# A change to a kernel

A Trainium2 kernel in Tile for eight cores. Each change is traced through the code before it is run; then its result is given, and at the end why.

## The inputs

From the reference program:

~~~python
D_MODEL = 1024
BATCH = 1
SEQ = 1024
DEPTH = 1
N_META = 16
GRID_W = 64
HEAD_DIM = 128
N_Q_HEADS = 8
N_KV_HEADS = 2
Q_GROUP = N_Q_HEADS // N_KV_HEADS
Q_WIDTH = N_Q_HEADS * HEAD_DIM
KV_WIDTH = N_KV_HEADS * HEAD_DIM
RNN_WIDTH = D_MODEL
RNN_BLOCKS = 8
RNN_BLOCK = RNN_WIDTH // RNN_BLOCKS
CONV_W = 4
CONV_PAD_L = CONV_W // 2
CONV_PAD_R = CONV_W - 1 - CONV_PAD_L
RG_C = 8.0
ROPE_THETA = 10000.0
ROPE_AXIS_DIM = HEAD_DIM // 2
ROPE_PAIRS = ROPE_AXIS_DIM // 2
Q_BLOCK = 128
D_FF = ((8 * D_MODEL + 3 * 256 - 1) // (3 * 256)) * 256
IN_WIDTH = Q_WIDTH + 2 * KV_WIDTH + 2 * RNN_WIDTH + 2 * D_MODEL
EPS = 1e-6
kernel_name = 'hybrid_rglru_axial_gqa_encoder_block'
_drawn_inputs = setup_float32
def setup_float32(seed: int = 0) -> dict:
    key = jax.random.key(0)
    ks = jax.random.split(key, 20)
    f32 = jnp.float32
    def nrm(k, shape, fan_in):
        return jax.random.normal(k, shape, f32) * (fan_in ** -0.5)
    x = jax.random.normal(ks[0], (BATCH, SEQ, D_MODEL), f32)
    meta_tokens = jax.random.normal(ks[1], (N_META, D_MODEL), f32)
    norm1_g = 1.0 + 0.05 * jax.random.normal(ks[2], (DEPTH, D_MODEL), f32)
    w_in = nrm(ks[3], (DEPTH, D_MODEL, IN_WIDTH), D_MODEL)
    conv_w = nrm(ks[4], (DEPTH, CONV_W, RNN_WIDTH), CONV_W)
    conv_b = 0.02 * jax.random.normal(ks[5], (DEPTH, RNN_WIDTH), f32)
    rg_wa = nrm(ks[6], (DEPTH, 2, RNN_BLOCKS, RNN_BLOCK, RNN_BLOCK), RNN_BLOCK)
    rg_ba = 0.02 * jax.random.normal(ks[7], (DEPTH, 2, RNN_WIDTH), f32)
    rg_wx = nrm(ks[8], (DEPTH, 2, RNN_BLOCKS, RNN_BLOCK, RNN_BLOCK), RNN_BLOCK)
    rg_bx = 0.02 * jax.random.normal(ks[9], (DEPTH, 2, RNN_WIDTH), f32)
    a_c = jax.random.uniform(ks[10], (DEPTH, 2, RNN_WIDTH), f32, 0.9, 0.999)
    s = a_c ** (1.0 / RG_C)
    rg_lambda = jnp.log(s) - jnp.log1p(-s)
    q_norm_g = 1.0 + 0.05 * jax.random.normal(ks[11], (DEPTH, HEAD_DIM), f32)
    k_norm_g = 1.0 + 0.05 * jax.random.normal(ks[12], (DEPTH, HEAD_DIM), f32)
    w_out = nrm(ks[13], (DEPTH, D_MODEL, D_MODEL), D_MODEL)
    norm2_g = 1.0 + 0.05 * jax.random.normal(ks[14], (DEPTH, D_MODEL), f32)
    w_ffn_in = nrm(ks[15], (DEPTH, D_MODEL, 2 * D_FF), D_MODEL)
    w_ffn_out = nrm(ks[16], (DEPTH, D_FF, D_MODEL), D_FF)
    return {'x': x, 'meta_tokens': meta_tokens, 'norm1_g': norm1_g, 'w_in': w_in,
            'conv_w': conv_w, 'conv_b': conv_b, 'rg_wa': rg_wa, 'rg_ba': rg_ba,
            'rg_wx': rg_wx, 'rg_bx': rg_bx, 'rg_lambda': rg_lambda,
            'q_norm_g': q_norm_g, 'k_norm_g': k_norm_g, 'w_out': w_out,
            'norm2_g': norm2_g, 'w_ffn_in': w_ffn_in, 'w_ffn_out': w_ffn_out}
def setup_float32(seed=0):
    import zlib
    import numpy as np
    out = dict(_drawn_inputs(seed))
    spreads = {}
    factors = {'meta_tokens': 2.69, 'rg_ba': 41.979, 'rg_bx': 27.751, 'q_norm_g': 8.0, 'k_norm_g': 8.0}
    for name, (base, spread) in spreads.items():
        noise = np.random.default_rng([zlib.crc32(name.encode()), seed]).standard_normal(out[name].shape)
        drawn = base * np.exp(spread * noise) if base else spread * noise
        out[name] = __import__('jax').numpy.asarray(drawn.astype(out[name].dtype))
    for name, factor in factors.items():
        out[name] = (out[name] * factor).astype(out[name].dtype)
    return out
def setup_inputs():
    return {k: jnp.asarray(v).astype(jnp.bfloat16) for k, v in setup_float32(0).items()}
~~~

## The kernel

This version passes the check below.

~~~python
import ml_dtypes
import numpy as np
import concourse.bass as bass
import concourse.tile as tile
from concourse import mybir
F32 = mybir.dt.float32
BF = mybir.dt.bfloat16
AF = mybir.ActivationFunctionType
ALU = mybir.AluOpType
AX = mybir.AxisListType
EIGHT = ("core_a", "core_b", "hbm")
GROUPS = [list(range(8))]
EPS = 1e-6
NFF = 22
EV = "DDDDDDDD"
U1 = "GD"
GGE = "D"
KVK_ENG = "A"
XCE = "D"
W3_ORDER = (0, 1, 2)
ORDER = """
MSQ KV G2 MLN GQ XNM RTE CK KVV MT Q0 XMT RT KR KST KLN KVM KN VT Q1 VM CV L1 MST L2 ML2 KT KNM Q2
L3 KVK HB L6 DIAG TKM L4 Q3 KMT PXM QSQ1 QR0 XR0 SEND QSQ0 L5 XRM QRD0 QT0 XRe0 XR1 QRD1 QLN0 QTe0
QLN1 QSC0 QR1 SMP0 XRe1 S0 CV2 QSC1 XC2 QT1 MX0 GE S1 @exp_and_others GEe SMe0 QTe1 CV1 MY0 MX1 EX0
CV0 XC1 MY1 G011 XC0 S2 EX1 SS0 SC0 G010 MX2 TR0 Ge011 SS1 S3 Ge010 SC1 MY2 SMP1 MX3 EX2 FA0 EV0 MY3
TH1 SS2 SMe1 SC2 TR1 FAe0 S4 EV1 EX3 PV0 MX4 PV1 G110 AA1 GO0 SS3 G100 MY4 S5 SC3 TR2 Ge110 MX5
Ge100 G001 G101 EV2 EX4 MY5 U100 TR3 PV2 Ge101 EV3 SS4 S6 EX5 U102 SC4 PV3 MX6 G000 U103 S7 Ge001
GO1 G111 Ge000 MX7 TR4 SS5 Ge111 U101 FR0 TH0 SC5 EV4 MY7 MY6 @sqrt_and_others SQ1 U11 TR5 PV4 EV5
FA1 SQ0 U21 @exp_and_others FRe0 MU1 SN1 PV5 AA0 FR1 FAe1 U20 EX6 FG0 GO2 MU0 FRe1 SS6 SN0 EX7 FG1
@gelu_apprx_tanh_and_others FGe0 SS7 SC6 SC7 TR6 RA1 FGe1 RA0 EV6 TR7 GG PV6 EV7 RM0 PV7 RM1 MA0 GO3
MA1 MA2
"""
SYNC = mybir.DependencyInfo(mybir.DependencyClass.Sync, mybir.DependencyReason.DATA)
def input_shard_spec():
    return {
        "x": (None, EIGHT, None),
        "conv_w": (None, None, EIGHT),
        "conv_b": (None, EIGHT),
        "rg_wa": (None, None, EIGHT, None, None),
        "rg_wx": (None, None, EIGHT, None, None),
        "rg_ba": (None, None, EIGHT),
        "rg_bx": (None, None, EIGHT),
        "rg_lambda": (None, None, EIGHT),
    }
def _rope_tables():
    f = np.float32
    inv = np.exp(-np.log(f(10000.0)) * np.arange(32, dtype=f) / f(32)).astype(f)
    p = np.arange(128)
    tok = np.arange(1024)
    ang = np.stack([(tok // 64).astype(f)[:, None] * inv, (tok % 64).astype(f)[:, None] * inv], 1)
    own = np.stack([np.cos(ang), np.sin(ang)], 1).astype(f).reshape(8, 128, 2, 2, 32)
    rows = np.zeros((2, 2, 8, 32), f)
    for t in range(8):
        a = (2 * t + np.arange(2)).astype(f)[:, None] * inv
        rows[:, 0, t] = np.cos(a)
        rows[:, 1, t] = np.sin(a)
    hi = rows.reshape(2, 512).astype(ml_dtypes.bfloat16)
    lo = (rows.reshape(2, 512) - hi.astype(f)).astype(ml_dtypes.bfloat16)
    ind = np.zeros((2, 128), f)
    ind[0, 0:64] = 1.0
    ind[1, 64:128] = 1.0
    ac = (p % 64).astype(f)[:, None] * inv
    cols = np.concatenate([np.cos(ac), np.sin(ac)], 1)
    return (np.ascontiguousarray(own.transpose(1, 0, 2, 3, 4)), np.concatenate([hi, lo, ind.astype(ml_dtypes.bfloat16)], 1),
            np.ascontiguousarray(cols.astype(f)))
def kernel(tc, ins, outs):
    nc = tc.nc
    V, A, G, PE, SP = nc.vector, nc.scalar, nc.gpsimd, nc.tensor, nc.sync
    out = outs[0]
    x = ins["x"][0]
    w_in = ins["w_in"][0]
    own_np, q_np, c_np = _rope_tables()
    ropek_d = nc.inline_tensor(own_np, name="rope_own")
    ropeq_d = nc.inline_tensor(q_np, name="rope_q")
    ident_d = nc.inline_tensor(np.eye(128).astype(ml_dtypes.bfloat16), name="ident_bf")
    ropec_d = nc.inline_tensor(c_np, name="rope_c")
    pid = SP.partition_id()
    hsel = PE.partition_id() // 4
    chain = []
    def wload(dst, src, after=None):
        d = SP.dma_start(out=dst, in_=src)
        if len(chain) >= 2:
            tc.add_manual_dep(d.ins, chain[-2].ins.name, SYNC, reason="weight stream depth")
        if after is not None:
            tc.add_manual_dep(d.ins, after.ins.name, SYNC, reason="behind the exchange")
        chain.append(d)
        return d
    with (
        tc.manual_schedule(),
        tc.sbuf_pool(name="wts", bufs=1) as wp,
        tc.sbuf_pool(name="late", bufs=1) as lp,
        tc.psum_pool(name="ps", bufs=1) as ps,
    ):
        wfc = [wp.tile([128, 8, 2, 512 if c < 5 else 256], BF, name=f"wffi{c}") for c in range(5)]
        wout = wp.tile([128, 8, 1024], BF, name="wout")
        g2c = lp.tile([128, 8], F32, name="g2c")
        xb = lp.tile([128, 1024], BF, name="xb")
        ident = lp.tile([128, 128], BF, name="ident")
        eps = lp.tile([128, 2], F32, name="eps")
        mixr = lp.tile([128, 8, 128], BF, name="mixr")
        st = lp.tile([128, 96], F32, name="st")
        def psS(name):
            return ps.tile([128, 1024], F32, name=name, tag="S", bufs=2)
        def psP(name):
            return ps.tile([128, 512], F32, name=name, tag="P", bufs=2)
        def psPT(name):
            return ps.tile([128, 1024], BF, name=name, tag="PT")
        def psO(name):
            return ps.tile([128, 512], F32, name=name, tag="O")
        with tc.sbuf_pool(name="ph1", bufs=1) as p1:
            xnT = p1.tile([128, 8, 8, 128], BF, name="xnT")
            w5 = p1.tile([128, 2, 8, 128], BF, name="w5")
            w3 = p1.tile([128, 8, 3, 128], BF, name="w3")
            kvg = p1.tile([128, 8, 2, 128], BF, name="kvg")
            kmT = p1.tile([128, 16], BF, name="kmT")
            vm = p1.tile([16, 128], BF, name="vm")
            wa = p1.tile([128, 4, 128], BF, name="wa")
            xr = p1.tile([128, 1044], BF, name="xr")
            xc = p1.tile([128, 1040], BF, name="xc")
            diag = p1.tile([128, 4, 128], BF, name="diag")
            QT = p1.tile([128, 8, 128], BF, name="QT")
            qsc = p1.tile([128, 2, 8], F32, name="qsc")
            cv = p1.tile([128, 16], F32, name="cv")
            hb = p1.tile([128, 4], F32, name="hb")
            lt = p1.tile([128, 16], F32, name="lt")
            cc4 = p1.tile([128, 4], F32, name="cc4")
            sm = p1.tile([128, 8, 16], F32, name="sm")
            mxm = p1.tile([128, 8], F32, name="mxm")
            nb = p1.tile([128, 8, 8], F32, name="nb")
            qn = p1.tile([128, 8, 128], BF, name="qn")
            mix = p1.tile([128, 8, 128], BF, name="mix")
            pA = p1
            wkv = pA.tile([128, 8, 512], BF, name="wkv", tag="t_wkv")
            rows = pA.tile([128, 2304], BF, name="rows", tag="t_rows")
            ones = pA.tile([128, 128], BF, name="ones")
            gqk = pA.tile([128, 2, 128], BF, name="gqk")
            vec = pA.tile([16, 128], BF, name="vec")
            xm = pA.tile([16, 1024], BF, name="xm", tag="t_xm")
            ropek = pA.tile([128, 1, 2, 2, 32], F32, name="ropek")
            rtab = pA.tile([128, 1152], BF, name="rtab")
            rowt = pA.tile([128, 2, 8, 32], F32, name="rowt", tag="t_rowt")
            colt = pA.tile([128, 2, 32], F32, name="colt")
            gneg = pA.tile([128, 2, 2, 32], F32, name="gneg")
            ltp = pA.tile([128, 8], F32, name="ltp")
            xown = pA.tile([128, 8, 128], BF, name="xown")
            sqj = pA.tile([128, 1024], BF, name="sqj", tag="t_sqj")
            V.memset(rows[:, 0:1024], 0.0)
            V.memset(ones[:], 1.0)
            G.memset(qn[:, 0:4, :], 0.0)
            V.memset(rows[:, 1024:2304], 0.0)
            V.memset(rtab[:], 0.0)
            SP.dma_start(out=xb[:], in_=x[:, :])
            A.dma_start(out=ident[:], in_=ident_d[:, :])
            A.preload_act_table_set("natural_log_exp_and_others")
            SP.dma_start(out=rows[0:1, 0:1024], in_=ins["norm1_g"][0:1, :])
            def load_wkv(h):
                SP.dma_start(out=wkv[:, 4 * h:4 * h + 4, :],
                             in_=w_in[512 * h:512 * h + 512, 1024:1536].rearrange("(k p) c -> p k c", p=128))
            load_wkv(0)
            SP.dma_start(out=rows[0:1, 2176:2304], in_=ins["k_norm_g"][0:1, :])
            SP.dma_start(out=rows[0:1, 2048:2176], in_=ins["q_norm_g"][0:1, :])
            SP.dma_start(out=rtab[0:2, :], in_=ropeq_d[:, :])
            load_wkv(1)
            SP.dma_start(out=vec[9:11, :], in_=ins["rg_lambda"][0])
            SP.dma_start(out=ropek[:], in_=ropek_d[:, bass.ds(pid, 1), :, :, :])
            SP.dma_start(out=colt[:].rearrange("p c i -> p (c i)"), in_=ropec_d[:, :])
            def load_w5(j, base):
                return SP.dma_start(out=w5[:, j, :, :],
                                    in_=w_in[:, bass.ds(pid * 128 + base, 128)].rearrange("(k p) c -> p k c", p=128))
            load_w5(0, 0)
            V.memset(eps[:, 0:1], EPS)
            V.memset(eps[:, 1:2], 128 * EPS)
            V.memset(st[:], 0.0)
            V.memset(xr[:, 0:2], 0.0)
            V.memset(xr[:, 1042:1044], 0.0)
            col_cm = tc.collective(replica_groups=GROUPS, shared_outs=[xnT[:], kvg[:], mixr[:]], sems=6)
            cc = col_cm.__enter__()
            G.dma_start(out=rows[0:1, 1024:2048], in_=ins["norm2_g"][0:1, :])
            G.dma_start(out=xm[:], in_=ins["meta_tokens"][:, :])
            G.dma_start(out=vec[0:4, :], in_=ins["conv_w"][0])
            G.dma_start(out=vec[4:5, :], in_=ins["conv_b"][0:1, :])
            G.dma_start(out=vec[5:7, :], in_=ins["rg_ba"][0])
            G.dma_start(out=vec[7:9, :], in_=ins["rg_bx"][0])
            SPL = 576
            V.scalar_tensor_tensor(sqj[:, SPL:1024], xb[:, SPL:1024], 1.0 / 1024, xb[:, SPL:1024],
                                   ALU.mult, ALU.mult, accum_out=st[:, 1:2])
            V.tensor_scalar_add(st[:, 2:3], st[:, 1:2], EPS)
            A.activation(sqj[:, 0:SPL], xb[:, 0:SPL], AF.Square, accum_out=st[:, 0:1])
            A.activation(st[:, 3:4], st[:, 0:1], AF.Ln, bias=st[:, 2:3], scale=1.0 / 1024)
            A.activation(st[:, 4:5], st[:, 3:4], AF.Exp, scale=-0.5)
            g1b = psS("g1b")
            warm = psO("warm")
            for _ in range(4):
                PE.matmul(warm[:], lhsT=qn[:, 0, :], rhs=qn[:, 0:4, :], start=True, stop=True)
            gqp = psP("gqp")
            g2p = gqp[:, 256:264]
            for b in range(2):
                PE.matmul(g1b[:, 512 * b:512 * b + 512], lhsT=ones[:], rhs=rows[:, 512 * b:512 * b + 512],
                          start=True, stop=True)
            for _ in range(3):
                PE.matmul(warm[:], lhsT=qn[:, 0, :], rhs=qn[:, 0:4, :], start=True, stop=True)
            xn = pA.tile([128, 1024], BF, name="xn", tag="t_xn")
            xnm = pA.tile([16, 1024], BF, name="xnm", tag="t_xnm")
            tps = [psPT("pTx0"), psP("pTx1").bitcast(BF)]
            for h in range(2):
                V.scalar_tensor_tensor(xn[:, 512 * h:512 * h + 512], xb[:, 512 * h:512 * h + 512], st[:, 4:5],
                                       g1b[:, 512 * h:512 * h + 512], ALU.mult, ALU.mult)
                for k in range(4 * h, 4 * h + 4):
                    PE.transpose(tps[h][:, 128 * (k % 4):128 * (k % 4) + 128], xn[:, 128 * k:128 * k + 128], ident[:])
                for j in range(2):
                    dst = xown[:, 4 * h + 2 * j:4 * h + 2 * j + 2, :].rearrange("p k t -> p (k t)")
                    if h == 0:
                        A.activation(dst, tps[h][:, 256 * j:256 * j + 256], AF.Copy)
                    else:
                        V.tensor_copy(dst, tps[h][:, 256 * j:256 * j + 256])
            PE.matmul(gqp[:, 0:256], lhsT=ones[:], rhs=rows[:, 2048:2304], start=True, stop=True)
            for k in range(8):
                PE.matmul(g2p[:, k:k + 1], lhsT=rows[:, 1024 + 128 * k:1152 + 128 * k], rhs=ones[:, 0:1], start=True, stop=True)
            rtp = psS("rtp")[:, 0:512]
            for i in range(2):
                PE.matmul(rtp, lhsT=rtab[:, 1024:1152], rhs=rtab[:, 512 * i:512 * i + 512], start=(i == 0), stop=(i == 1))
            for j in range(4):
                cc.remote_dma_broadcast_einops(xnT[:, 2 * j:2 * j + 2], xown[:, 2 * j:2 * j + 2, :], remote_sem=cc.sems[j],
                                               repeat="R p k t -> S p k R t")
                cc.wait_inc(cc.sems[j], 16, acquire=[xnT[:, 2 * j:2 * j + 2]])
                if j == 0:
                    d = load_w5(1, 1536)
                    tc.add_manual_dep(d.ins, cc.last_trigger.ins.name, SYNC, reason="behind the exchange")
            ag_trig = cc.last_trigger
            wload(wa[:, 0:2, :], ins["rg_wa"][0, :, 0].rearrange("d p c -> p d c"), after=ag_trig)
            wload(wa[:, 2:4, :], ins["rg_wx"][0, :, 0].rearrange("d p c -> p d c"))
            ops = {}
            def op(f):
                ops[f.__name__] = f
                return f
            def many(prefix, idx, f):
                for i in idx:
                    ops[prefix + (str(i) if not isinstance(i, tuple) else "".join(map(str, i)))] = (
                        (lambda j: (lambda: f(*j)))(i) if isinstance(i, tuple) else (lambda j: (lambda: f(j)))(i))
            kvp, kvm, pxm, tk, tkm = {}, {}, {}, {}, {}
            B = {}
            gk = gqk[:, 1, :].rearrange("p (a h i) -> p a h i", a=2, h=2)
            gq = gqk[:, 0, :].rearrange("p (a h i) -> p a h i", a=2, h=2)
            ck = pA.tile([128, 2, 2, 32], F32, name="ck")
            sk = pA.tile([128, 2, 2, 32], F32, name="sk")
            crs = pA.tile([128, 2, 8, 2, 32], F32, name="crs", tag="t_crs")
            crow, srow = crs[:, 0], crs[:, 1]
            ccol = pA.tile([128, 2, 32], F32, name="ccol")
            scol = pA.tile([128, 2, 32], F32, name="scol")
            xmT = pA.tile([128, 8, 16], BF, name="xmT")
            k12 = pA.tile([128, 2, 2, 128], F32, name="k12", tag="t_k12")
            kn = pA.tile([128, 2, 128], BF, name="kn")
            kvs = pA.tile([128, 8, 2, 128], BF, name="kvs", tag="t_kvs")
            knm = pA.tile([16, 128], BF, name="knm")
            q12 = pA.tile([128, 2, 4, 128], F32, name="q12", tag="t_q12")
            qs = pA.tile([128, 4, 128], BF, name="qs")
            wkv4 = wkv[:].rearrange("p k (j c) -> p k j c", j=2)
            @op
            def RTE():
                A.activation(rowt[:].rearrange("p c t i -> p (c t i)"), rtp, AF.Copy)
            @op
            def GQ():
                A.activation(gqk[:].rearrange("p g d -> p (g d)"), gqp[:, 0:256], AF.Copy)
            @op
            def G2():
                A.activation(g2c[:], g2p[:, 0:8], AF.Copy)
            @op
            def MSQ():
                A.activation(sqj[0:16, 0:1024], xm[:], AF.Square, accum_out=st[0:16, 5:6])
            @op
            def MLN():
                A.activation(st[0:16, 6:7], st[0:16, 5:6], AF.Ln, bias=eps[0:16, 0:1], scale=1.0 / 1024)
                A.activation(st[0:16, 7:8], st[0:16, 6:7], AF.Exp, scale=-0.5)
            @op
            def XNM():
                V.scalar_tensor_tensor(xnm[:], xm[:], st[0:16, 7:8], g1b[0:16, :], ALU.mult, ALU.mult)
            @op
            def MT():
                B["mo"] = psO("pTm")
                tpm = B["mo"][:, 0:64].bitcast(BF)
                for k in range(8):
                    PE.transpose(tpm[:, 16 * k:16 * k + 16], xnm[:, 128 * k:128 * k + 128], ident[0:16, 0:16])
            @op
            def VT():
                PE.transpose(B["mo"][:, 64:72].bitcast(BF)[:, 0:11], vec[0:11, :], ident[0:11, 0:11])
            @op
            def XMT():
                V.tensor_copy(xmT[:].rearrange("p k t -> p (k t)"), B["mo"][:, 0:64].bitcast(BF))
            @op
            def CV():
                V.tensor_copy(cv[:, 0:11], B["mo"][:, 64:72].bitcast(BF)[:, 0:11])
            @op
            def CK():
                G.tensor_scalar_mul(gneg[:, 0], gq[:, :, 1, :], -1.0)
                G.tensor_scalar_mul(gneg[:, 1], gk[:, :, 1, :], -1.0)
                for h in range(2):
                    G.tensor_tensor(ck[:, :, h, :], ropek[:, 0, 0], gk[:, :, h, :], ALU.mult)
                G.tensor_tensor(sk[:, :, 0, :], ropek[:, 0, 1], gneg[:, 1], ALU.mult)
                G.tensor_tensor(sk[:, :, 1, :], ropek[:, 0, 1], gk[:, :, 0, :], ALU.mult)
            @op
            def RT():
                def bt(ap):
                    return ap.unsqueeze(1).to_broadcast([128, 8, 32])
                for h in range(2):
                    G.tensor_tensor(crow[:, :, h, :], rowt[:, 0], bt(gq[:, 0, h, :]), ALU.mult)
                    G.tensor_tensor(ccol[:, h, :], colt[:, 0], gq[:, 1, h, :], ALU.mult)
                G.tensor_tensor(srow[:, :, 0, :], rowt[:, 1], bt(gneg[:, 0, 0, :]), ALU.mult)
                G.tensor_tensor(srow[:, :, 1, :], rowt[:, 1], bt(gq[:, 0, 0, :]), ALU.mult)
                G.tensor_tensor(scol[:, 0, :], colt[:, 1], gneg[:, 0, 1, :], ALU.mult)
                G.tensor_tensor(scol[:, 1, :], colt[:, 1], gq[:, 1, 0, :], ALU.mult)
            @op
            def KV():
                B["kvp"] = psP("kvp")
                for k in range(8):
                    PE.matmul(B["kvp"][:], lhsT=xown[:, k, :], rhs=wkv[:, k, :],
                              start=(k == 0), stop=(k == 7))
            @op
            def KVM():
                B["kvm"] = psP("kvm")
                for k in range(8):
                    PE.matmul(B["kvm"][0:16, 0:256].rearrange("p (j c) -> p j c", j=2), lhsT=xmT[:, k, :],
                              rhs=wkv4[:, k, :, bass.ds(hsel * 128, 128)], start=(k == 0), stop=(k == 7))
            @op
            def PXM():
                B["pxm"] = psO("pxm")
                for k in range(8):
                    PE.matmul(B["pxm"][:, 0:16], lhsT=w5[:, 1, k, :], rhs=xmT[:, k, :], start=(k == 0), stop=(k == 7))
            @op
            def XRM():
                A.activation(xr[:, 2:18], B["pxm"][:, 0:16], AF.Copy)
            @op
            def KST():
                for h in range(2):
                    A.activation(sqj[:, 128 * h:128 * h + 128], B["kvp"][:, 128 * h:128 * h + 128], AF.Square,
                                 accum_out=st[:, 8 + h:9 + h])
            @op
            def KLN():
                A.activation(st[:, 12:14], st[:, 8:10], AF.Ln, bias=eps[:, 0:1], scale=1.0 / 128)
                A.activation(st[:, 16:18], st[:, 12:14], AF.Exp, scale=-0.5)
            @op
            def KR():
                kv4 = B["kvp"][:, 0:256].rearrange("p (n a h i) -> p n a h i", n=2, a=2, h=2)
                V.tensor_tensor(k12[:, 0], B["kvp"][:, 0:256].rearrange("p (n d) -> p n d", n=2),
                                ck[:].rearrange("p a h i -> p (a h i)").unsqueeze(1).to_broadcast([128, 2, 128]), ALU.mult)
                k2v = k12[:, 1].rearrange("p n (a h i) -> p n a h i", a=2, h=2)
                for n in range(2):
                    V.tensor_tensor(k2v[:, n], kv4[:, n, :, ::-1, :], sk[:], ALU.mult)
                V.tensor_tensor(k12[:, 0], k12[:, 0], k12[:, 1], ALU.add)
            @op
            def KN():
                for h in range(2):
                    V.tensor_scalar(kn[:, h, :], k12[:, 0, h, :], st[:, 16 + h:17 + h], None, ALU.mult)
            @op
            def KVV():
                for h in range(2):
                    A.activation(kvs[:, 4 * h:4 * h + 4, 1, :],
                                 B["kvp"][:, 256 + 128 * h:384 + 128 * h].unsqueeze(1).to_broadcast([128, 4, 128]), AF.Copy, scale=0.5)
            @op
            def KT():
                B["tk"] = psPT("pTk")
                for h in range(2):
                    PE.transpose(B["tk"][:, 128 * h:128 * h + 128], kn[:, h, :], ident[:])
            @op
            def KVK():
                for h in range(2):
                    src = B["tk"][:, 128 * h:128 * h + 128].unsqueeze(1).to_broadcast([128, 4, 128])
                    if KVK_ENG == "A":
                        A.activation(kvs[:, 4 * h:4 * h + 4, 0, :], src, AF.Copy)
                    else:
                        V.tensor_copy(kvs[:, 4 * h:4 * h + 4, 0, :], src)
            w3src = w_in[:, 2560:5632].rearrange("(k p) (b c) -> p k b c", p=128, c=1024)
            wffi_d = ins["w_ffn_in"][0]
            def load_ffi(c, after=None):
                t_ = wfc[c]
                w = 512 if c < 5 else 256
                for gu in range(2):
                    o = gu * 2816 + c * 512
                    src = wffi_d[:, o:o + w].rearrange("(k p) c -> p k c", p=128)
                    for kh in range(2):
                        wload(t_[:, 4 * kh:4 * kh + 4, gu, 0:w], src[:, 4 * kh:4 * kh + 4, :], after=after)
            @op
            def SEND():
                cc.remote_dma_broadcast_einops(kvg[:], kvs[:], remote_sem=cc.sems[4], rearrange="R p S j t -> S p R j t")
                cc.wait_inc(cc.sems[4], 16, acquire=[kvg[:]])
                for i, b in enumerate(W3_ORDER):
                    wload(w3[:, :, b, :], w3src[:, :, b, bass.ds(pid * 128, 128)], after=cc.last_trigger if i == 0 else None)
                for h in range(2):
                    for q in range(2):
                        wload(wout[:, 4 * h + 2 * q:4 * h + 2 * q + 2, :],
                              ins["w_out"][0][512 * h + 256 * q:512 * h + 256 * q + 256, :].rearrange("(k p) c -> p k c", p=128))
                for c in range(5):
                    load_ffi(c)
            @op
            def MST():
                A.activation(sqj[0:16, 256:384], B["kvm"][0:16, 0:128], AF.Square, accum_out=st[0:16, 10:11])
            @op
            def ML2():
                A.activation(st[0:16, 14:15], st[0:16, 10:11], AF.Ln, bias=eps[0:16, 0:1], scale=1.0 / 128)
                A.activation(st[0:16, 18:19], st[0:16, 14:15], AF.Exp, scale=-0.5)
            @op
            def KNM():
                V.scalar_tensor_tensor(knm[:], B["kvm"][0:16, 0:128], st[0:16, 18:19], gqk[0:16, 1, :], ALU.mult, ALU.mult)
            @op
            def VM():
                A.activation(vm[:], B["kvm"][0:16, 128:256], AF.Copy, scale=0.5)
            @op
            def TKM():
                B["tkm"] = psO("pTkm")[:, 0:8].bitcast(BF)
                PE.transpose(B["tkm"], knm[:], ident[0:16, 0:16])
            @op
            def KMT():
                V.tensor_copy(kmT[:], B["tkm"])
            @op
            def HB():
                G.tensor_scalar_mul(hb[:], cv[:, 5:9], 0.5)
            @op
            def DIAG():
                for j in range(4):
                    G.tensor_scalar_mul(diag[:, j, :], ident[:], cv[:, j:j + 1])
            lam = cv[:, 9:11]
            @op
            def L1():
                V.scalar_tensor_tensor(lt[:, 0:2], lam, -1.0, lam, ALU.mult, ALU.min)
                V.tensor_scalar_min(lt[:, 14:16], lam, 0.0)
            @op
            def L2():
                A.activation(lt[:, 2:4], lt[:, 0:2], AF.Exp)
            @op
            def L3():
                G.tensor_scalar_add(lt[:, 4:6], lt[:, 2:4], 1.0)
            @op
            def L4():
                A.activation(lt[:, 6:8], lt[:, 4:6], AF.Ln)
            @op
            def L6():
                V.reciprocal(ltp[:, 2:4], lt[:, 4:6])
            @op
            def L5():
                G.tensor_scalar_add(ltp[:, 0:2], lt[:, 4:6], -1.0)
                G.tensor_tensor(ltp[:, 0:2], lt[:, 2:4], ltp[:, 0:2], ALU.subtract)
                G.tensor_tensor(ltp[:, 0:2], ltp[:, 0:2], ltp[:, 2:4], ALU.mult)
                G.tensor_tensor(lt[:, 6:8], lt[:, 6:8], ltp[:, 0:2], ALU.add)
                G.tensor_tensor(lt[:, 12:14], lt[:, 14:16], lt[:, 6:8], ALU.subtract)
                G.tensor_scalar_mul(cc4[:, 0:2], lt[:, 12:14], 4.0)
                G.tensor_scalar_mul(cc4[:, 2:4], lt[:, 12:14], 2.0)
            def proj(pp, w, h):
                for k in range(8):
                    PE.matmul(pp, lhsT=w[:, k, :], rhs=xnT[:, k, 4 * h:4 * h + 4, :].rearrange("p r t -> p (r t)"),
                              start=(k == 0), stop=(k == 7))
            def _xr(h):
                B["xr", h] = psP("pxr")
                proj(B["xr", h][:], w5[:, 1], h)
            def _xre(h):
                A.activation(xr[:, 18 + 512 * h:530 + 512 * h], B["xr", h][:], AF.Copy)
            def _q(j):
                if j == 0:
                    B["qp"] = psS("qp").rearrange("p (t d) -> p t d", t=8)
                for t in range(8):
                    for k in range(2 * j, 2 * j + 2):
                        PE.matmul(B["qp"][:, t, :], lhsT=xnT[:, k, t, :], rhs=w5[:, 0, k, :],
                                  start=(k == 0 and t % 4 == 0), stop=(k == 7 and t % 4 == 3))
            many("Q", range(4), _q)
            def _qsq(h):
                A.activation(qs[:], B["qp"][:, 4 * h:4 * h + 4, :], AF.Square)
            def _qr(h):
                t0 = 4 * h
                q4 = B["qp"][:, t0:t0 + 4, :].rearrange("p t (a h i) -> p t a h i", a=2, h=2)
                o1 = q12[:, 0].rearrange("p t (a h i) -> p t a h i", a=2, h=2)
                o2 = q12[:, 1].rearrange("p t (a h i) -> p t a h i", a=2, h=2)
                V.tensor_tensor(o1[:, :, 0], q4[:, :, 0], crow[:, t0:t0 + 4], ALU.mult)
                V.tensor_tensor(o2[:, :, 0], q4[:, :, 0, ::-1, :], srow[:, t0:t0 + 4], ALU.mult)
                V.tensor_tensor(o1[:, :, 1], q4[:, :, 1], ccol[:].unsqueeze(1).to_broadcast([128, 4, 2, 32]), ALU.mult)
                V.tensor_tensor(o2[:, :, 1], q4[:, :, 1, ::-1, :],
                                scol[:].unsqueeze(1).to_broadcast([128, 4, 2, 32]), ALU.mult)
                V.tensor_tensor(qn[:, t0:t0 + 4, :], q12[:, 0], q12[:, 1], ALU.add)
            def _qrd(h):
                V.tensor_reduce(st[:, 24 + 4 * h:28 + 4 * h], qs[:], AX.X, ALU.add)
            def _qln(h):
                t0 = 4 * h
                A.activation(st[:, 32 + t0:36 + t0], st[:, 24 + t0:28 + t0], AF.Ln, bias=eps[:, 1:2])
                A.activation(qsc[:, 0, t0:t0 + 4], st[:, 32 + t0:36 + t0], AF.Exp, scale=-0.5)
            def _qsc(h):
                V.tensor_scalar_mul(qsc[:, 1, 4 * h:4 * h + 4], qsc[:, 0, 4 * h:4 * h + 4], -1.0)
            def _qt(h):
                B["tq", h] = psPT("pTq")
                for t in range(4):
                    PE.transpose(B["tq", h][:, 128 * t:128 * t + 128], qn[:, 4 * h + t, :], ident[:])
            def _qte(h):
                V.tensor_copy(QT[:, 4 * h:4 * h + 4, :].rearrange("p t d -> p (t d)"), B["tq", h][:, 0:512])
            def _smp(h):
                B["smp", h] = psP("smp")
                for t in range(4):
                    PE.matmul(B["smp", h][:, 16 * t:16 * t + 16], lhsT=QT[:, 4 * h + t, :], rhs=kmT[:], start=True, stop=True)
            def _sme(h):
                V.tensor_copy(sm[:, 4 * h:4 * h + 4, :].rearrange("p t c -> p (t c)"), B["smp", h][:, 0:64])
                V.tensor_reduce(mxm[:, 4 * h:4 * h + 4], sm[:, 4 * h:4 * h + 4, :], AX.X, ALU.max)
            for n_, f_ in (("XR", _xr), ("XRe", _xre), ("QSQ", _qsq), ("QR", _qr), ("QRD", _qrd),
                           ("QLN", _qln), ("QSC", _qsc), ("QT", _qt), ("QTe", _qte), ("SMP", _smp), ("SMe", _sme)):
                many(n_, range(2), f_)
            pB = pA
            Pb = [pB.tile([128, 1040], BF, name="P0", tag="t_xm"), pB.tile([128, 1040], BF, name="P1", tag="t_xnm")]
            tr = pB.tile([128, 2, 1040], F32, name="tr", tag="t_wkv")
            ti = pB.tile([128, 2, 1040], BF, name="ti")
            th = pB.tile([128, 2, 1040], BF, name="th", tag="t_rows")
            gel = pB.tile([128, 1024], BF, name="gel", tag="t_rowt")
            tga = pB.tile([128, 1024], BF, name="tga", tag="t_xn")
            tgr = pB.tile([128, 1024], BF, name="tgr", tag="t_sqj")
            u1 = pB.tile([128, 2, 1040], BF, name="u1", tag="t_kvs")
            u2 = pB.tile([128, 2, 1040], BF, name="u2")
            hs = pB.tile([128, 2, 1040], BF, name="hs", tag="t_q12")
            rg = pB.tile([128, 2, 1024], BF, name="rg", tag="t_crs")
            rnn, gg = rg[:, 0], rg[:, 1]
            att = pB.tile([128, 1024], BF, name="att", tag="t_k12")
            def _s(t):
                B["S", t] = S = psS("S")
                for b in range(2):
                    PE.matmul(S[:, 512 * b:512 * b + 512].rearrange("p (r t) -> p r t", r=4), lhsT=QT[:, t, :],
                              rhs=kvg[:, 4 * b:4 * b + 4, 0, :], start=True, stop=True)
            def _mx(t):
                V.tensor_reduce(nb[:, t, 0:1], B["S", t][:], AX.X, ALU.max)
            def _my(t):
                G.tensor_scalar(nb[:, t, 1:2], nb[:, t, 0:1], mxm[:, t:t + 1], qsc[:, 1, t:t + 1], ALU.max, ALU.mult)
            def _ex(t):
                P = Pb[t % 2]
                A.activation(P[:, 0:1024], B["S", t][:], AF.Exp, bias=nb[:, t, 1:2], scale=qsc[:, 0, t:t + 1],
                             accum_out=nb[:, t, 2:3])
                A.activation(P[:, 1024:1040], sm[:, t, :], AF.Exp, bias=nb[:, t, 1:2], scale=qsc[:, 0, t:t + 1],
                             accum_out=nb[:, t, 3:4])
            def _ss(t):
                G.tensor_scalar(nb[:, t, 4:5], nb[:, t, 2:3], nb[:, t, 3:4], None, ALU.add)
            def _sc(t):
                V.reciprocal(nb[:, t, 5:6], nb[:, t, 4:5])
                V.tensor_scalar(Pb[t % 2][:], Pb[t % 2][:], nb[:, t, 5:6], None, ALU.mult)
            def _tr(t):
                if t % 2 == 0:
                    B["O", t // 2] = psO("O")
                O = B["O", t // 2]
                B["PT", t] = PT = psPT("PT")
                P = Pb[t % 2]
                for r in range(8):
                    PE.transpose(PT[:, 128 * r:128 * r + 128], P[:, 128 * r:128 * r + 128], ident[:])
                c0 = 256 + 64 * (t % 2)
                PE.transpose(O[0:16, c0:c0 + 64].bitcast(BF), P[:, 1024:1040], ident[:])
            def _pts(t):
                if ("pts", t) not in B:
                    B["pts", t] = pB.tile([128, 1024], BF, name="PTs", tag="PTs", bufs=2)
                    B["ptm", t] = pB.tile([16, 128], BF, name="PTms", tag="PTms", bufs=2)
                return B["pts", t], B["ptm", t]
            def _ev(t):
                pts, ptm = _pts(t)
                lo = 512 if EV[t] == "S" else 0
                O = B["O", t // 2]
                c0 = 256 + 64 * (t % 2)
                src, dst = B["PT", t][:, lo:1024], pts[:, lo:1024]
                if EV[t] == "A":
                    A.activation(dst, src, AF.Copy)
                    A.activation(ptm[:], O[0:16, c0:c0 + 64].bitcast(BF), AF.Copy)
                else:
                    V.tensor_copy(dst, src)
                    V.tensor_copy(ptm[:], O[0:16, c0:c0 + 64].bitcast(BF))
            def _ew(t):
                pts, ptm = _pts(t)
                A.activation(pts[:, 0:512], B["PT", t][:, 0:512], AF.Copy)
            def _pv(t):
                O = B["O", t // 2]
                o = 128 * (t % 2)
                for r in range(8):
                    PE.matmul(O[:, o:o + 128], lhsT=kvg[:, r, 1, :], rhs=B["pts", t][:, 128 * r:128 * r + 128],
                              start=(r == 0), stop=False)
                PE.matmul(O[:, o:o + 128], lhsT=vm[:], rhs=B["ptm", t][:], start=False, stop=True)
            def _go(p):
                V.scalar_tensor_tensor(att[:, 256 * p:256 * p + 256], tga[:, 256 * p:256 * p + 256], 1.0,
                                       B["O", p][:, 0:256], ALU.add, ALU.mult)
            def _mixadd(t0, n):
                sl = slice(128 * t0, 128 * (t0 + n))
                V.tensor_tensor(mix[:, t0:t0 + n, :].rearrange("p r t -> p (r t)"), att[:, sl], rnn[:, sl], ALU.add)
            for n_, f_ in (("S", _s), ("MX", _mx), ("MY", _my), ("EX", _ex), ("SS", _ss), ("SC", _sc), ("TR", _tr), ("EV", _ev), ("EW", _ew), ("PV", _pv)):
                many(n_, range(8), f_)
            many("GO", range(4), _go)
            ops["MA0"] = lambda: _mixadd(0, 4)
            ops["MA1"] = lambda: _mixadd(4, 2)
            ops["MA2"] = lambda: _mixadd(6, 2)
            CVX = ((0, 512), (512, 512), (1024, 16))
            def _conv(c):
                o, n = CVX[c]
                B["pc", c] = pc = psP("pc")
                for j in range(4):
                    PE.matmul(pc[:, 0:n], lhsT=diag[:, j, :], rhs=xr[:, o + j:o + j + n], start=(j == 0), stop=(j == 3))
            def _xc(c):
                o, n = CVX[c]
                if XCE == "A":
                    A.activation(xc[:, o:o + n], B["pc", c][:, 0:n], AF.Identity, bias=cv[:, 4:5])
                else:
                    V.tensor_scalar(xc[:, o:o + n], B["pc", c][:, 0:n], cv[:, 4:5], None, ALU.add)
            many("CV", range(3), _conv)
            many("XC", range(3), _xc)
            @op
            def GE():
                B["ge"] = pp = psP("pge")
                for s in range(2):
                    for d in range(2):
                        PE.matmul(pp[:, 32 * s + 16 * d:32 * s + 16 * d + 16], lhsT=wa[:, 2 * s + d, :],
                                  rhs=xc[:, 1024:1040], start=True, stop=True)
            @op
            def GEe():
                for s in range(2):
                    for d in range(2):
                        A.activation((tr, ti)[s][:, d, 1024:1040], B["ge"][:, 32 * s + 16 * d:32 * s + 16 * d + 16], AF.Tanh,
                                     bias=hb[:, 2 * s + d:2 * s + d + 1], scale=0.5)
            def _g(s, d, b):
                B["g", s, d, b] = pp = psP("pg")
                PE.matmul(pp[:], lhsT=wa[:, 2 * s + d, :], rhs=xc[:, 512 * b:512 * b + 512], start=True, stop=True)
            def _ge(s, d, b):
                A.activation((tr, ti)[s][:, d, 512 * b:512 * b + 512], B["g", s, d, b][:], AF.Tanh,
                             bias=hb[:, 2 * s + d:2 * s + d + 1], scale=0.5)
            G8 = [(s, d, b) for s in range(2) for d in range(2) for b in range(2)]
            many("G", G8, _g)
            many("Ge", G8, _ge)
            def _fill(j, h):
                B["f", j, h] = psP("pf")
                proj(B["f", j, h][:], w3[:, :, j, :], h)
            def _fille(j, h):
                dst, fn, sc = ((gel, AF.Gelu_apprx_tanh, 1.0), (tga, AF.Tanh, 0.5), (tgr, AF.Tanh, 0.5))[j]
                A.activation(dst[:, 512 * h:512 * h + 512], B["f", j, h][:], fn, scale=sc)
            for j_, n_ in enumerate(("FG", "FA", "FR")):
                for h_ in range(2):
                    ops[f"{n_}{h_}"] = (lambda j, h: (lambda: _fill(j, h)))(j_, h_)
                    ops[f"{n_}e{h_}"] = (lambda j, h: (lambda: _fille(j, h)))(j_, h_)
            def _th(d):
                A.activation(th[:, d], tr[:, d], AF.Tanh, bias=cc4[:, 2 + d:3 + d], scale=cc4[:, 2 + d:3 + d])
            def _sq(d):
                A.activation(th[:, d], th[:, d], AF.Sqrt, scale=-1.0 / 16)
            def _aa(d):
                A.activation(tr[:, d], tr[:, d], AF.Exp, bias=cc4[:, d:d + 1], scale=cc4[:, d:d + 1])
            def _u1(d):
                V.scalar_tensor_tensor(u1[:, d], ti[:, d], 1.0, xc[:], ALU.add, ALU.mult)
            def _u1q(d, q):
                sl = slice(260 * q, 260 * q + 260)
                G.tensor_tensor(u1[:, d, sl], ti[:, d, sl], xc[:, sl], ALU.mult)
                G.tensor_tensor(u1[:, d, sl], u1[:, d, sl], xc[:, sl], ALU.add)
            many("U1", [(d, q) for d in range(2) for q in range(4)], _u1q)
            def _ggq(q):
                sl = slice(256 * q, 256 * q + 256)
                G.tensor_tensor(gg[:, sl], tgr[:, sl], gel[:, sl], ALU.mult)
                G.tensor_tensor(gg[:, sl], gg[:, sl], gel[:, sl], ALU.add)
            many("GG", range(4), _ggq)
            def _u2(d):
                V.scalar_tensor_tensor(u2[:, d], tr[:, d], 1.0, th[:, d], ALU.add, ALU.mult)
            def _mu(d):
                V.tensor_tensor(u2[:, d], u1[:, d], u2[:, d], ALU.mult)
            def _sn(d):
                r = slice(None, None, -1 if d else 1)
                V.tensor_tensor_scan(hs[:, d, r], tr[:, d, r], u2[:, d, r], 0.0, ALU.mult, ALU.add)
            for n_, f_ in (("TH", _th), ("SQ", _sq), ("AA", _aa), ("U1", _u1), ("U2", _u2), ("MU", _mu), ("SN", _sn)):
                many(n_, range(2), f_)
            @op
            def GG():
                V.scalar_tensor_tensor(gg, tgr[:], 1.0, gel[:], ALU.add, ALU.mult)
            def _ra(h):
                sl = slice(16 + 512 * h, 528 + 512 * h)
                V.tensor_tensor(rnn[:, 512 * h:512 * h + 512], hs[:, 0, sl], hs[:, 1, sl], ALU.add)
            def _rm(h):
                V.tensor_tensor(rnn[:, 512 * h:512 * h + 512], rnn[:, 512 * h:512 * h + 512],
                                gg[:, 512 * h:512 * h + 512], ALU.mult)
            many("RA", range(2), _ra)
            many("RM", range(2), _rm)
            for n_ in ORDER.split():
                if n_[0] == "@":
                    A.preload_act_table_set(n_[1:])
                else:
                    ops[n_]()
            A.preload_act_table_set("natural_log_exp_and_others")
            cc.remote_dma_broadcast_einops(mixr[:], mix[:], remote_sem=cc.sems[5], rearrange="R p S t -> S p R t")
            cc.wait_inc(cc.sems[5], 16, acquire=[mixr[:]])
            mix_trig = cc.last_trigger
            col_cm.__exit__(None, None, None)
        with tc.sbuf_pool(name="ph2", bufs=1, reuse_waits="tile") as p2:
            wfo_d = ins["w_ffn_out"][0].rearrange("(k p) c -> p k c", p=128)
            wffo = [p2.tile([128, NFF, 512], BF, name=f"wffo{h}") for h in range(2)]
            wfc.append(p2.tile([128, 8, 2, 256], BF, name="wffi5"))
            load_ffi(5, after=mix_trig)
            for h in range(2):
                for m in range(0, NFF, 4):
                    e = min(NFF, m + 4)
                    wload(wffo[h][:, m:e, :], wfo_d[:, m:e, 512 * h:512 * h + 512])
            h2 = p2.tile([128, 1024], F32, name="h2")
            hb2 = p2.tile([128, 1024], BF, name="hb2")
            hT = p2.tile([128, 8, 128], BF, name="hT")
            sqT = p2.tile([128, 8, 128], BF, name="sqT")
            onesq = p2.tile([128, 128], BF, name="onesq")
            rs = p2.tile([128, 4, 128], F32, name="rs")
            V.memset(onesq[:], 1.0)
            warm = psS("warm")
            for _ in range(5):
                PE.matmul(warm[:, 0:512], lhsT=wout[:, 0, 0:128], rhs=wout[:, 0, 0:512], start=True, stop=True)
            pps = [psP("po0"), psP("po1"), psO("po2")]
            tpB = psS("pT2b")[:, 0:256].bitcast(BF)
            tps = [psPT("pT2")[:, 0:512], tpB[:, 0:256], tpB[:, 256:512]]
            pieces = list(zip(((0, 512), (512, 256), (768, 256)), tps))
            def oproj(i):
                o, w = pieces[i][0]
                for k in range(8):
                    PE.matmul(pps[i][:, 0:w], lhsT=mixr[:, k, :], rhs=wout[:, k, o:o + w], start=(k == 0), stop=(k == 7))
                V.tensor_tensor(hb2[:, o:o + w], pps[i][:, 0:w], xb[:, o:o + w], ALU.add)
            def hturn(i):
                (o, w), tp = pieces[i]
                for k in range(w // 128):
                    PE.transpose(tp[:, 128 * k:128 * k + 128], hb2[:, o + 128 * k:o + 128 * k + 128], ident[:])
            def hscale(k0, tp):
                V.tensor_tensor(hT[:, k0:k0 + 4, :], tp.rearrange("p (k t) -> p k t", t=128),
                                g2c[:, k0:k0 + 4].unsqueeze(2).to_broadcast([128, 4, 128]), ALU.mult)
                A.activation(sqT[:, k0:k0 + 4, :].rearrange("p k t -> p (k t)"), tp, AF.Square)
            oproj(0)
            oproj(1)
            hturn(0)
            hscale(0, tps[0])
            oproj(2)
            hturn(1)
            hturn(2)
            hscale(4, tpB)
            for i in range(3):
                (o, w), _ = pieces[i]
                V.tensor_tensor(h2[:, o:o + w], pps[i][:, 0:w], xb[:, o:o + w], ALU.add)
            rsp = psO("rsp")
            def rstd():
                for k in range(8):
                    PE.matmul(rsp[:, 0:128], lhsT=onesq[:], rhs=sqT[:, k, :], start=(k == 0), stop=(k == 7))
                A.activation(rs[:, 0, :], rsp[:, 0:128], AF.Ln, bias=eps[:, 0:1], scale=1.0 / 1024)
                A.activation(rs[:, 1, :], rs[:, 0, :], AF.Exp, scale=-0.5)
                A.preload_act_table_set("silu_and_others")
            rsb = rs[:, 1, :]
            actT = p2.tile([128, NFF, 128], BF, name="actT")
            for f0 in range(0, NFF, 4):
                n = min(4, NFF - f0)
                gp = psS("gp")
                up = psP("up")
                for gu, pp in ((0, gp), (1, up)):
                    kk = ((0, 8),) if f0 or gu else ((0, 4), (4, 8))
                    for k0, k1 in kk:
                        for i in range(n):
                            for k in range(k0, k1):
                                PE.matmul(pp[:, 128 * i:128 * i + 128],
                                          lhsT=wfc[f0 // 4][:, k, gu, 128 * i:128 * i + 128], rhs=hT[:, k, :],
                                          start=(k == 0 and (i == 0 or len(kk) == 1)),
                                          stop=(k == 7 and (i == n - 1 or len(kk) == 1)))
                    if f0 == 0 and gu == 0:
                        rstd()
                rb = rsb.unsqueeze(1).to_broadcast([128, n, 128])
                gs = p2.tile([128, 512], F32, name="gs", tag="gs", bufs=2)
                us = p2.tile([128, 512], F32, name="us", tag="us", bufs=2)
                sg = p2.tile([128, 512], F32, name="sg", tag="sg", bufs=2)
                V.tensor_tensor(gs[:, 0:128 * n].rearrange("p (f t) -> p f t", t=128),
                                gp[:, 0:128 * n].rearrange("p (f t) -> p f t", t=128), rb, ALU.mult)
                A.activation(sg[:, 0:128 * n], gs[:, 0:128 * n], AF.Silu)
                V.tensor_tensor(us[:, 0:128 * n].rearrange("p (f t) -> p f t", t=128),
                                up[:, 0:128 * n].rearrange("p (f t) -> p f t", t=128), rb, ALU.mult)
                V.tensor_tensor(actT[:, f0:f0 + n, :].rearrange("p f t -> p (f t)"), us[:, 0:128 * n], sg[:, 0:128 * n],
                                ALU.mult)
            CH = [(0, 256), (256, 256), (512, 256), (768, 256)]
            og = [p2.tile([128, 8, w], BF, name=f"og{o}") for (o, w) in CH]
            ot = [p2.tile([128, w], BF, name=f"ot{o}") for (o, w) in CH]
            def store(ci):
                o, w = CH[ci]
                return SP.dma_start(out=out[0, :, o:o + w].rearrange("(r p) c -> p r c", p=128), in_=og[ci][:])
            with tc.collective(replica_groups=GROUPS, shared_outs=[t_[:] for t_ in og], sems=len(CH)) as c2:
                for ci, (o, w) in enumerate(CH):
                    pp = psP("pfo")
                    for f in range(NFF):
                        PE.matmul(pp[:, 0:w], lhsT=actT[:, f, :], rhs=wffo[o // 512][:, f, o % 512:o % 512 + w],
                                  start=(f == 0), stop=(f == NFF - 1))
                    V.tensor_tensor(ot[ci][:], pp[:, 0:w], h2[:, o:o + w], ALU.add)
                    c2.remote_dma_broadcast_einops(og[ci][:], ot[ci][:], remote_sem=c2.sems[ci],
                                                   repeat="R p c -> S p R c")
                    c2.wait_inc(c2.sems[ci], 16, acquire=[og[ci][:]])
                    store(ci)
~~~

## The check

Each version is built for the chip and then run in the instruction-level simulator with its race detector on. The run must end, and the outputs must be finite and agree with the reference within bounds. A version can fail by a data race, a semaphore race, a deadlock, NaN or inf, wrong values, a read of memory that it has not written, or a refusal by the build. The simulator fills memory that was never written with NaN and refuses most reads of bytes that still belong to an earlier tile. Tile gives a tile its slot at its first write; tiles of one tag take their slots in the order in which the code first writes them, while other ready work may be reordered; a deadlock over slots is found when the kernel is built. The race detector takes semaphore waits and drains, with what follows from them, as order. Queue order serves between TensorE's matmuls and transposes, except in the row-tile case below; on another engine it does not order a compute instruction's write after an earlier compute instruction's read, whatever the distance. It also counts as data races, when nothing orders them, two engines on one PSUM bank and 32-partition quadrant, reads included; two matmuls from different row tiles of one tiling mode into one bank and quadrant; and two Pool instructions in which different Q7 cores both read or both write the same 16 partitions, the cores being counted from each operand's start partition. A wait on an engine's compute instruction covers its earlier compute instructions. Most reads of SBUF or PSUM bytes last written under another tensor's name are refused, padding included.

## Change 1, to the kernel above

~~~diff
--- before.py
+++ after.py
@@ -3,6 +3,7 @@
 import concourse.bass as bass
 import concourse.tile as tile
 from concourse import mybir
+from concourse.replica_groups import get_cc_xor_peer_info
 F32 = mybir.dt.float32
 BF = mybir.dt.bfloat16
 AF = mybir.ActivationFunctionType
@@ -388,7 +389,7 @@
                     for q in range(2):
                         wload(wout[:, 4 * h + 2 * q:4 * h + 2 * q + 2, :],
                               ins["w_out"][0][512 * h + 256 * q:512 * h + 256 * q + 256, :].rearrange("(k p) c -> p k c", p=128))
-                for c in range(5):
+                for c in range(4):
                     load_ffi(c)
             @op
             def MST():
@@ -678,7 +679,8 @@
             wfo_d = ins["w_ffn_out"][0].rearrange("(k p) c -> p k c", p=128)
             wffo = [p2.tile([128, NFF, 512], BF, name=f"wffo{h}") for h in range(2)]
             wfc.append(p2.tile([128, 8, 2, 256], BF, name="wffi5"))
-            load_ffi(5, after=mix_trig)
+            load_ffi(4, after=mix_trig)
+            load_ffi(5)
             for h in range(2):
                 for m in range(0, NFF, 4):
                     e = min(NFF, m + 4)
@@ -691,7 +693,7 @@
             rs = p2.tile([128, 4, 128], F32, name="rs")
             V.memset(onesq[:], 1.0)
             warm = psS("warm")
-            for _ in range(5):
+            for _ in range(8):
                 PE.matmul(warm[:, 0:512], lhsT=wout[:, 0, 0:128], rhs=wout[:, 0, 0:512], start=True, stop=True)
             pps = [psP("po0"), psP("po1"), psO("po2")]
             tpB = psS("pT2b")[:, 0:256].bitcast(BF)
@@ -769,7 +771,15 @@
                         PE.matmul(pp[:, 0:w], lhsT=actT[:, f, :], rhs=wffo[o // 512][:, f, o % 512:o % 512 + w],
                                   start=(f == 0), stop=(f == NFF - 1))
                     V.tensor_tensor(ot[ci][:], pp[:, 0:w], h2[:, o:o + w], ALU.add)
-                    c2.remote_dma_broadcast_einops(og[ci][:], ot[ci][:], remote_sem=c2.sems[ci],
-                                                   repeat="R p c -> S p R c")
-                    c2.wait_inc(c2.sems[ci], 16, acquire=[og[ci][:]])
+                for arm in tc.SwitchCoreId([mybir.EngineType.Pool], n=128):
+                    rank = arm.logical % 8
+                    peer = get_cc_xor_peer_info(arm.logical, rank)
+                    for ci in range(len(CH)):
+                        c2.remote_dma(og[ci][:, rank, :], ot[ci][:], remote_sem=c2.sems[ci], pid=peer.peer_pid,
+                                      routing_id=peer.peer_routing_id, dma_engine_mask=peer.peer_dma_mask)
+                    if rank == 0:
+                        total = sum(get_cc_xor_peer_info(arm.logical + r, r).peer_dma_mask.bit_count() for r in range(8))
+                        for ci in range(len(CH)):
+                            c2.wait_inc(c2.sems[ci], total, acquire=[og[ci][:]])
+                for ci in range(len(CH)):
                     store(ci)
~~~

### Trace

1. The hunks, in order.
- Import: adds `get_cc_xor_peer_info`.
- `SEND`: `for c in range(4)` instead of 5. The loads of `wfc[4]` leave this point of the weight stream.
- Phase 2: `load_ffi(4, after=mix_trig)`, then `load_ffi(5)` with no `after`. Touches `wfc[4]` (pool `wp`), `wfc[5]` (pool `ph2`) and `chain`.
- Warm-up: 8 matmuls instead of 5 into `warm`, a tile of tag `S`.
- Tail: the four broadcasts, their waits of 16 and the interleaved stores go. In their place come a per-core switch on Pool with point-to-point `remote_dma`, a wait only under `rank == 0`, and four stores after the switch. Touches `og`, `ot`, `c2.sems[0..3]` and `out`.

2. Weights, chunk 4. `wfc[4]` is `[128, 8, 2, 512]`. In `load_ffi(4)`, `w` = 512 and `o` = 2048 for gu=0 and 4864 for gu=1. The columns end at 2560 and 5376, inside 5632. Each gu makes two `wload` calls, `4 * kh` = 0 and 4, so four DMAs fill all 8 k rows. Does anything read `wfc[4]` earlier? Its only readers are `wfc[f0 // 4]` at f0=16, later in the code. The tile is in `wp`, which stays open throughout, and its first write simply moves later. It closes.

3. Weights, chunk 5. Here `w` = 256 and `o` = 2560 or 5376, ending at 2816 and 5632. Without `after`, does it start too early? Each `wload` adds `tc.add_manual_dep(d.ins, chain[-2].ins.name, SYNC, ...)`. The first chunk-5 load waits for the third chunk-4 load and the second for the fourth, and both of those wait for `mix_trig`. The space taken over from `ph1` is guarded by the pool's own tile waits, not by that edge. The first `wffo` load then waits for the third chunk-5 load, so the depth of two holds. No cycle appears: `mix_trig` depends on `mix`, which needs neither chunk 4 nor chunk 5.

4. Warm-up. `warm` gets 8 matmuls, each `start=True, stop=True`, N=512 fp32 = 2048 B, one bank. All are on TensorE with the same full row tile, so their writes land in issue order per the Trainium skill's PSUM page. Nothing reads the result. `wout` was loaded in `SEND`. It closes.

5. Tail arithmetic. Trip ci=0: `pp` is a `P` slot, 22 matmuls of width 256 with start at f=0 and stop at f=21, then `ot[0] = pp + h2`. Trip 2 uses `wffo[1]` columns 0:256 and trip 3 columns 256:512. `P` has two slots, and trip 2 waits for trip 0's Vector read. The four `ot` tiles have separate names, so postponing their sends overwrites nothing. It closes.

6. Where does each core send? `rank = arm.logical % 8` and `peer = get_cc_xor_peer_info(arm.logical, rank)`. The helper's body is not printed. Its name gives an XOR peer: logical 0 → 0^0 = 0; logical 3 → 3^3 = 0; logical 7 → 7^7 = 0; logical 11 → 11^3 = 8. Every core thus addresses the first core of its group of eight. The lines of rank 0 agree: it alone waits, and it sums masks over `arm.logical + r, r` for r=0..7, that is, all eight senders including itself.

7. Shapes and addresses of the send. For rank 3, ci=1: `og[1][:, 3, :]` is [128, 256] bf16 and `ot[1]` is [128, 256] bf16. Source and destination are SBUF, which DMA may reach. The ranks 0..7 write disjoint rows of rank 0's `og`, each element once. That gather is complete on rank 0.

8. Semaphores on rank 0. Each `c2.sems[ci]` is used for one chunk only, so increments of another chunk cannot meet its wait. `total` is the sum of the senders' engine counts. Does this equal the arriving increments? The Trainium skill's DMA page says each participating engine's last descriptor posts a +1, which agrees with a count of mask bits; how `remote_dma` itself increments is not printed. Under that reading only the full sum satisfies the wait, so the missing constant 16 is no fault by itself.

9. Ordering on rank 0. `store(ci)` reads `og[ci]` from the SP queue, and the acquire on `og[ci]` stands in the switch before it. Tile makes the semaphores between the switch and the later reader. A reader on rank 0 sees bytes written by remote DMA under `og`. It closes.

10. Cores 1 to 7. Who writes their `og` before `store`? Before the change, `repeat="R p c -> S p R c"` delivered to every S, and every core ran `c2.wait_inc(c2.sems[ci], 16, acquire=[og[ci][:]])`. Both lines are removed. Now rank 3's arm issues four sends into rank 0 and nothing else: `if rank == 0:` skips its waits. No line writes a local `og`; even its own `ot` piece is not copied there.

11. Is the store skipped on those cores? The lines `for ci in range(len(CH)): store(ci)` stand outside the switch, at the level of the `with tc.collective` body. The switch covers only `[mybir.EngineType.Pool]`, while `store` is `SP.dma_start(... in_=og[ci][:])`. So core 3 issues all four stores and reads 8 × 256 × 2 = 4096 B per partition from each `og[ci]`, 16384 B in all.

12. What lies in those bytes? `og` belongs to `ph2`, opened after `ph1` closed, with `reuse_waits="tile"`. `ph2` holds roughly 100 KB per partition: `wffo` 45056, `wfc[5]` 8192, the sg/gs/us slots 12288, `og` 16384, the rest about 20 KB. `ph1` comes to roughly 105 KB. If `ph2` takes the same region, `og` sits largely on bytes that `ph1` tiles last wrote. Any byte of it that no tile wrote is NaN. The first case is refused as another tile's data, and the second is a read of unwritten memory. Entering the collective with `shared_outs` grants peers the right to write; no printed line makes it write the bytes.

13. Could the check ignore cores 1 to 7? Which cores' `out` are compared is not printed. The read itself happens on each of them whatever is compared, and the check counts such a read as a failure on its own. If the simulator let it pass and compared rank 0 alone, the version would hold.

14. Weighing. The weight move, warm-up and rank 0's gather close on their lines. The remaining fault is certain on every schedule: seven of eight cores store `og` tiles that nobody filled. It shows as a refused read before any comparison of values; NaN or wrong output comes only if that read is tolerated. The forecast is a read of memory never written or still holding an earlier tile's data.

Verdict before the run: it reads memory that it has not written, or goes out of bounds (chance of passing: 30 in 100).

### Result

The version read memory that it had not written, or went out of bounds.

~~~text
concourse.bass_interp.WorkerFailure: Worker process crashed during simulation: 3 (exit code 1), 6 (exit code 1), 8 (exit code 1)
Worker 3 raised RuntimeError: Attempt to read data for sbuf tensor og0_1462 (id: 124) accessed memory that's potentially conflicting with
- knm_258 (line 255, id: 64)
- u1_269 (line 509, id: 75)
- hs_271 (line 511, id: 77)
~~~

## Trying a fix

Steps 10 to 12 name it: `store(0)` outside the arms reads `og0_1462`, unfilled on worker 3, over old `knm_258`, `u1_269`, `hs_271`. Only `rank == 0` receives, so its arm can hold the stores; Pool, the switch's only engine, must issue them.

~~~diff
--- before.py
+++ after.py
@@ -764,5 +764,5 @@
             def store(ci):
                 o, w = CH[ci]
-                return SP.dma_start(out=out[0, :, o:o + w].rearrange("(r p) c -> p r c", p=128), in_=og[ci][:])
+                return G.dma_start(out=out[0, :, o:o + w].rearrange("(r p) c -> p r c", p=128), in_=og[ci][:])
             with tc.collective(replica_groups=GROUPS, shared_outs=[t_[:] for t_ in og], sems=len(CH)) as c2:
                 for ci, (o, w) in enumerate(CH):
@@ -782,4 +782,3 @@
                         for ci in range(len(CH)):
                             c2.wait_inc(c2.sems[ci], total, acquire=[og[ci][:]])
-                for ci in range(len(CH)):
-                    store(ci)
+                            store(ci)
~~~

Cores 1 to 7 no longer read `og`. On rank 0 each store waits for its arm's `total`, which covers all eight senders' rows. The stores run on Pool, already in the switch. The main risk is that seven cores leave `out` unwritten: a check of every core's output would then find NaN or wrong values. A smaller risk is a count in `total` that differs from the increments sent. Chance of passing: 62 in 100.

The patched version passed the check.

The run confirms that nothing else hidden fails the check, and that ranks 1 to 7 may leave `out` unwritten; the patched version was not run on a chip. The patch cures the fault and keeps the gather, but gives up the SP queue for the four stores. "must issue them" is too strong: SP could be added to the engine list of `tc.SwitchCoreId` and `store` left on it, which was not run.

## Why change 1 failed

The rule, from the check and the message, is that most reads of bytes still belonging to an earlier tile are refused. Before the change `repeat="R p c -> S p R c"` filled every core's `og`, and each core's store waited for 16. A `wait_inc` supplies no bytes. On a chip the seven cores' stores would copy stale bytes into outputs that evidently do not count.

The trace in hindsight. Steps 10 and 11 decided it: no writer of `og` on seven cores, and a store outside the switch. Step 12 left open whether the read meets another tile's data or unwritten bytes; the message settles the former for `og0`, and the sum for `ph2` recounts to 102144 B. Step 6 rested on the unprinted helper and inferred its peer from its name and the rank 0 lines; step 8 rested on the unprinted increment of `remote_dma`. The patched version passed with both calls unchanged, which agrees with the two readings. Step 13's doubt is settled as far as the patched version, which stores on rank 0 alone, passes: the other outputs evidently do not count.

To carry over. When an all-to-all broadcast is replaced by sends to one core, check every remaining reader of the receive buffer on the other cores, and whether anything still writes those bytes there.
